# A change to a kernel

A Trainium2 kernel in raw Bass. Each change is traced through the code before it is run; then its result is given, and at the end why.

## The inputs

From the reference program:

~~~python
D_MODEL = 1024
BATCH = 1
SEQ = 512
DEPTH = 1
MEM_LEN = 256
HEAD_DIM = 64
NSA_HEADS = 16
NSA_KV_GROUPS = 4
NSA_HPG = NSA_HEADS // NSA_KV_GROUPS
CMP_LEN = 32
CMP_STRIDE = 16
CMP_HIDDEN = 256
SEL_BLOCK = 64
SEL_TOPK = 8
WINDOW = 512
Q_BLOCK = 128
ROPE_THETA = 500000.0
ROPE_DIM = HEAD_DIM // 4
RNN_WIDTH = D_MODEL
RNN_BLOCKS = 16
RNN_BLOCK_DIM = RNN_WIDTH // RNN_BLOCKS
CONV_WIDTH = 4
RGLRU_C = 8.0
XATTN_HEADS = 4
XATTN_WIDTH = XATTN_HEADS * HEAD_DIM
D_FF = 4 * D_MODEL
N_BRANCHES = 3
RMS_EPS = 1e-6
NSA_Q = NSA_HEADS * HEAD_DIM
NSA_KV = NSA_KV_GROUPS * HEAD_DIM
NSA_GATES = NSA_HEADS * 3
IN_WIDTHS = (NSA_Q, NSA_KV, NSA_KV, NSA_KV, NSA_KV, NSA_KV, NSA_KV, NSA_GATES,
             RNN_WIDTH, RNN_WIDTH, XATTN_WIDTH, N_BRANCHES * D_MODEL)
D_IN = sum(IN_WIDTHS)
DEPTH_2 = 2
SSM_WIDTH = 512
SSM_GROUP = 16
SSM_GROUPS = SSM_WIDTH // SSM_GROUP
SSM_STATE = 64
LOG_DT_MIN = math.log(1e-3)
LOG_DT_MAX = math.log(1e-1)
ATTN_HEADS = 8
D_FF_2 = 2816
def setup_inputs(seed=0):
    out = dict(first_inputs(seed))
    for name, value in second_inputs(seed + 1).items():
        if name != "x":
            out[name + "_2"] = value
    return out
def setup_inputs(seed=0):
    import zlib
    import numpy as np
    out = dict(_drawn_inputs(seed))
    spreads = {}
    factors = {'g_mix': 7.248,
     'cmp_pos_k': 8.0,
     'cmp_pos_v': 28.111,
     'b_rg_a': 8.0,
     'b_rg_i': 8.0,
     'g_mem': 8.0,
     'g_mlp': 2.957,
     'g_final': 2.69,
     'mod_b_2': 2.959,
     'norm_pre_2': 4.381,
     'norm_post_2': 5.799,
     'ssm_a_re_2': 64.0,
     'ssm_a_im_2': 12.371,
     'ssm_log_dt_2': 17.417,
     'ssm_b_re_2': 22.168,
     'ssm_b_im_2': 27.854,
     'ssm_c_re_2': 24.095,
     'ssm_c_im_2': 24.708}
    for name, (base, spread) in spreads.items():
        noise = np.random.default_rng([zlib.crc32(name.encode()), seed]).standard_normal(out[name].shape)
        drawn = base * np.exp(spread * noise) if base else spread * noise
        out[name] = __import__('jax').numpy.asarray(drawn.astype(out[name].dtype))
    for name, factor in factors.items():
        out[name] = (out[name] * factor).astype(out[name].dtype)
    return out
~~~

## The kernel

This version passes the check below. Parts that the changes do not touch are left out, as marked.

~~~python
import itertools
import math
from contextlib import ExitStack
import numpy as np
import concourse.bass as bass
from concourse import mybir
F32 = mybir.dt.float32
F32R = mybir.dt.float32r
BF16 = mybir.dt.bfloat16
ALU = mybir.AluOpType
ACT = mybir.ActivationFunctionType
AX = mybir.AxisListType
NEG = -1e30
EPS = 1e-6
SC = 0.125
# ... lines 16 to 21 left out
    at = 0
# ... lines 23 to 29 left out
NPR = _cols(PR, [("g_mix", 8), ("g_mlp", 8), ("g_final", 8), ("g_mem", 8), ("conv_w", 32), ("conv_b", 8),
                 ("b_a", 8), ("b_i", 8), ("lam", 8), ("mod_b", 144), ("npre", 48), ("npost", 48), ("c", 8),
                 ("fb", 16), ("are", 64), ("aim", 64), ("ldt", 64), ("pos_k", 16), ("pos_v", 16)])
class Done:
    def __init__(self, tag, sem, marks):
        self.tag, self.sem, self.n, self.marks = tag, sem, 0, marks
    def up(self, *names):
        self.n += 1
        for x in names:
            self.marks[x] = (self.tag, self.n)
        return self.sem, 1
# ... lines 41 to 43 left out
    def now(self):
        return self.sem, self.n
# ... lines 46 to 50 left out
        self.m = min(w, 128)
        self.cols = kts * w
SSM_STEPS = [("u", 0)] * 12 + [("h", 0)] + [("f", 0)] * 3 + [
# ... lines 54 to 59 stand in the diff
    S = []
    def add(name, srcs, kts, w, **kw):
        S.append(Stage(name, srcs, kts, w, **kw))
# ... lines 63 to 71 left out
    add("mk", [A["w_mk"]], 8, 256, raw=True, n=256)
# ... lines 73 to 99 left out
    before = None
    for st in S:
        st.b = [b + g for g in range(len(st.srcs))]
        b += len(st.srcs)
        st.o = []
        st.split = []
        st.ahead = []
# ... lines 107 to 112 left out
        st.first = not st.raw and (before is None or before.raw)
        before = st
    for st, nx in zip(S, S[1:] + [None]):
        for g in range(len(st.srcs)):
            more = (st, g + 1) if g + 1 < len(st.srcs) else (nx, 0) if nx is not None and not nx.raw else None
            st.ahead.append(None if st.raw else more)
    return {st.name: st for st in S}, S
def program(nc, A, out, marks_in):
    marks = {}
    ctx = ExitStack()
    with ctx:
        def sb(name, shape, dt=F32):
            return ctx.enter_context(nc.sbuf_tensor(name, shape, dt))
        def sem(name):
            return ctx.enter_context(nc.semaphore(name))
        TE, AC, DV, PO = [Done(x, sem(f"{x}_done"), marks) for x in ("pe", "act", "dve", "pool")]
        dones = {d.tag: d for d in (TE, AC, DV, PO)}
        def at(*name):
            if marks_in is None:
                return TE.sem, 1
            tag, n = marks_in[name]
            return dones[tag].sem, n
        cf = sb("cf", [128, NCF])
        cb_ = sb("cb", [128, NCB], BF16)
        pr = sb("pr", [128, NPR])
        hT = sb("hT", [128, 8, 512])
        XH = sb("XH", [128, 8, 512], F32R)
# ... lines 140 to 150 stand in the diff
        st = sb("st", [128, 80])
        with nc.sbuf_tensor("HH", [128, 8, 512], F32R) as HH, nc.sbuf_tensor("HL", [128, 8, 512], F32R) as HL, \
                nc.sbuf_tensor("YT", [128, 8, 512], F32) as YT:
            pass
        with nc.sbuf_tensor("lower", [128, 4096], F32), nc.sbuf_tensor("GH", [128, 4, 512], F32R) as GH, \
                nc.sbuf_tensor("GL", [128, 4, 512], F32R) as GL:
            pass
        BIG = sb("BIG", [128, 16384])
        banks = [ctx.enter_context(nc.psum_tensor(f"pb{i}", [128, 512], F32)) for i in range(8)]
        w_landed = [sem(f"w_landed{i}") for i in range(3)]
        mod_landed = [sem(f"mod_landed{i}") for i in range(2)]
        const_landed, x_landed, w2_landed, rg_landed, mem_landed, xo_landed = [sem(n) for n in (
# ... lines 163 to 170 stand in the diff
            o, n = CF[name]
            return cf[0:rows, o + a:o + (n if b is None else b)]
        def cbf(name, a=0, b=None, rows=128):
            o, n = CB[name]
            return cb_[0:rows, o + a:o + (n if b is None else b)]
        def p(name, i=0, n=1, rows=128):
            o, _ = PR[name]
            return pr[0:rows, o + i:o + i + n]
        def big(at_, *shape):
            n = math.prod(shape)
            v = BIG[:, at_:at_ + n]
            if len(shape) == 2:
                return v.rearrange("p (a b) -> p a b", a=shape[0])
            return v
        def last_mm(name):
            return at("mm", st_of[name].o[-1][-1])
        qT = big(0, 8, 512)
        ksd = big(4096, 4, 512)
        kwd = big(6144, 4, 512)
        V = big(8192, 4, 512)
        yrnn = big(10240, 8, 512)
        kvd = [big(10240, 4, 512), big(12288, 4, 512)]
        kcT = big(14336 + 256, 124)
        Vc = big(14336 + 384, 4, 64)
        gate = big(14336 + 640, 4, 48)
        hcmp = [big(14336 + 832, 2, 124), big(14336 + 1080, 2, 124)]
        w2s = [big(14336 + 1328, 2, 128), big(14336 + 1584, 2, 64)]
        PcTs = [big(14336 + 832 + 512 * i, 512) for i in range(2)]
        PcS = big(14336 + 1856, 124)
        qx = cf[:, CF["ropeC"][0]:CF["ropeC"][0] + 1024].rearrange("p (a b) -> p a b", a=2)
        XP = [big(4096 + 516 * i, 516) for i in range(2)]
        wrg = big(14336, 2048).rearrange("p (a k n) -> p a k n", a=2, k=8)
        memT = big(6144, 8, 256)
        wxo = big(14336, 4, 512)
        kx = big(5376, 2, 256)
        Vx = big(8192, 2, 256)
        ox = big(8704, 2, 512)
        yx = big(4096, 8, 512)
        ym = yrnn
        csil = cols[:, 0:8]
        sp4, u1, u2, u3, nsp8 = [cols[:, 16 + 8 * i:24 + 8 * i] for i in range(5)]
        def newc(i, n=8):
            return cols[:, 64 + i:64 + i + n]
# ... lines 214 to 228 stand in the diff
        craw = wt
        dmask, ksb, mt2 = mreg[:, 0:512], mreg[:, 512:1024], mreg[:, 1024:2048]
        free0 = CF["ropeC"][0]
        Rr, Ri, Rs = [cf[:, free0 + 288 * i:free0 + 288 * i + 288].rearrange("p (g k) -> p g k", g=32) for i in range(3)]
# ... lines 233 to 238 stand in the diff
            eng.wait_ge(lag_stored, 16 * 8 * (l + 1))
            for x in answer_stored:
                eng.wait_ge(x, 16 * 2 * (l + 1))
        def nsa_unit(n):
# ... lines 243 to 245 left out
            b0 = 64 * (h % 2)
            w = 128 * (i + 1)
            ql = qT[b0:b0 + 64, h // 2, i * 128:(i + 1) * 128]
            br = [(ql, ksd[b0:b0 + 64, g, 0:w], w, True, False, lambda kb: V[:, kb, g * 64:(g + 1) * 64]),
                  (ql, kwd[b0:b0 + 64, g, 0:w], w, True, True, lambda kb: V[:, kb, 256 + g * 64:256 + (g + 1) * 64])]
            return dict(i=i, br=br, b0=b0, dst=ql, gates=gate[:, i, 3 * h + 1:3 * h + 3],
                        extra=(Vc[0:31, g, :], PcTs[n4 % 2][0:31, j * 128:(j + 1) * 128], n4))
        def cross_unit(n):
            h, i = n // 4, n % 4
            b0 = 64 * (h % 2)
# ... lines 256 to 268 stand in the diff
            for d in dones.values():
                if d is not own and (marks_in is None or marks_in[("bar", i, d.tag)][1] > 0):
                    eng.wait_ge(*at("bar", i, d.tag))
# ... lines 272 to 275 left out
        def _(sp):
            sp.dma_start(cf[:, :], A["cf"]).then_inc(const_landed, 16)
            sp.dma_start(BIG[:, 0:NCB], A["cb"]).then_inc(const_landed, 16)
            sp.dma_start(pr[:, :], A["pr"]).then_inc(const_landed, 16)
# ... lines 280 to 309 left out
            for s, g in blocks:
                ahead(s.b[g])
                if s.name == "qx":
# ... lines 313 to 317 left out
                    sp.dma_start(big(14336, 2048), A["w_rg"]).then_inc(rg_landed, 16)
# ... lines 319 to 330 left out
        def _(pe):
# ... lines 332 to 351 left out
            def wide_gemm(s, xh, xl, xw):
                tiles = s.o[0] + s.o[1]
                for t, half in ((0, 0), (1, 0), (0, 1), (1, 1), (2, 1), (3, 1), (2, 0), (3, 0)):
# ... lines 355 to 361 left out
                    for k in range(4):
# ... lines 363 to 365 left out
                        cs, dst, fin = slice(512 * k, 512 * k + 512), banks[o % 2][:, :], not first and k == 3
# ... lines 367 to 380 left out
            def gemm(s, xh, xl=None, xw=None):
# ... lines 382 to 385 left out
                for g, b in enumerate(s.b):
# ... lines 387 to 392 left out
                    for t, o in enumerate(s.o[g]):
                        if o >= 2:
                            pe.wait_ge(*at("ev", o - 2))
                        for k in range(kts):
# ... lines 397 to 399 left out
                            if s.tok:
                                dst, cs = banks[o % 2][:, 0:w], slice(k * w, (k + 1) * w)
# ... lines 402 to 408 left out
                            else:
                                dst, cs = banks[o % 2][0:s.m, 0:n], slice(k * w + t * 128, k * w + t * 128 + s.m)
# ... lines 411 to 423 left out
            def run(s, xh, xl=None, xw=None, after=None):
                for whole in gemm(s, xh, xl, xw):
                    if whole:
                        if after is not None:
                            after()
                        tick()
# ... lines 430 to 459 left out
                                                p_tile(n, j)[:, kb * 128:(kb + 1) * 128], c("ident"))
                    x.then_inc(*TE.up(("turn", kind, n, j)))
            def values(kind, n, u):
                b0 = u["b0"]
# ... lines 464 to 478 left out
            def attend(kind, units, between=None, job=None):
                for n, u in enumerate(units):
                    if between is not None:
                        between(n)
                    scores(kind, n, u)
                    if n >= 2:
                        values(kind, n - 2, units[n - 2])
                    if n >= 1:
                        turn(kind, n - 1, units[n - 1])
                    tick()
                    if job is not None:
                        next(job, None)
                n = len(units)
                values(kind, n - 2, units[n - 2])
                turn(kind, n - 1, units[n - 1])
                values(kind, n - 1, units[n - 1])
# ... lines 495 to 548 left out
            def cmp_scores(n):
# ... lines 550 to 554 left out
                for j in (0, 2, 1, 3):
                    h = 4 * g + j
                    b0 = 64 * (h % 2)
# ... lines 558 to 571 left out
                    x = nc.tensor.transpose(banks[2][0:31, j * 128:(j + 1) * 128], PcS[:, j * 31:(j + 1) * 31], c("ident"))
# ... lines 573 to 588 left out
            def gates(j):
# ... lines 590 to 666 left out
            def ffn(l, f):
# ... lines 668 to 670 left out
                extra = ssm_build(l) if f == 0 else iter(())
# ... lines 672 to 692 left out
            def turn_u(l, ft):
                pe.wait_ge(*at("ev", st_of[("u", l)].o[1][1]))
                if ft > 0:
                    pe.wait_ge(*at("u8", l, ft - 1))
                if ft == 0:
                    pe.wait_ge(perm_landed, 16)
# ... lines 699 to 703 left out
                x.then_inc(*TE.up(("ssm_a", l, ft)))
# ... lines 705 to 732 left out
            def turn_y(l, ft):
                for half in range(2):
                    pe.wait_ge(*at("ty", l, ft, half))
                if ft > 0:
                    pe.wait_ge(*at("gy", l, ft - 1))
# ... lines 738 to 743 stand in the diff
                pre(r)
                jobs = {"u": gemm(st_of[("u", l)], XH, XL, xw(r)), "f": gemm(st_of[("f", l)], XH, XL),
                        "v": gemm(st_of[("mv", l)], XH, XL)}
                for what, ft in SSM_STEPS:
                    if what in jobs:
                        next(jobs[what])
                    elif what == "a":
                        turn_u(l, ft)
                    elif what == "b":
                        drive(l, ft)
                    elif what == "c":
                        answer(l, ft)
                    elif what == "d":
                        turn_y(l, ft)
                tiles = itertools.count()
                def turn_f():
                    tile = next(tiles)
                    if tile == 0:
                        pe.wait_ge(*at("f_in", l))
                        for t in range(4):
                            x = nc.tensor.transpose(banks[4][:, 8 * t:8 * t + 8], tmps[6][0:8, t * 128:(t + 1) * 128],
                                                    c("ident")[0:8, 0:8])
                        x.then_inc(*TE.up(("f_out", l)))
                    if tile == 8:
                        pe.wait_ge(*at("log_f", l))
                        for t in range(4):
# ... lines 770 to 782 stand in the diff
                post(r)
                ffn(l, 1)
        @block.scalar
        def _(act):
# ... lines 787 to 791 left out
            act.wait_ge(*AC.now())
            actf(u1, u1, ACT.Exp, scale=-1.0).then_inc(*AC.up(("lam_exp",)))
            def hi(s, g):
# ... lines 795 to 798 left out
                actf(whl[i % 2][0][:, 0:s.cols], wslots[b % 3][:, 0:s.cols], ACT.Copy).then_inc(*AC.up(("hi", b)))
            def evict(s, fn, ahead=True):
# ... lines 801 to 811 left out
            def run(s, fn):
                for _ in evict(s, fn):
                    pass
# ... lines 815 to 823 left out
            def root(r, n, bank=3, done=None):
                act.wait_ge(*(done or at("sq_mm", r, 7)))
                actf(rcol[:, 0:n // 128], banks[bank][:, 0:n // 128], ACT.Sqrt, bias=c("eps")).then_inc(*AC.up(("root", r)))
                act.wait_ge(*at("spread", r))
                act.wait_ge(*at("rst_old", r))
                actf(rst[:, 0:n], banks[4][:, 0:n], ACT.Copy).then_inc(*AC.up(("rst", r)))
            def high(r, k, x, dst, *free):
                for f in free:
                    act.wait_ge(*f)
                actf(dst[:, k, :], x, ACT.Copy).then_inc(*AC.up(("xh", r, k)))
# ... lines 834 to 838 left out
            def copy_to(dst):
                def fn(j, o, bank):
                    act.wait_ge(*at("mm", o))
                    actf(dst(j), bank[:, 0:dst(j).shape[-1]], ACT.Copy).then_inc(*AC.up(("ev", o)))
# ... lines 843 to 848 left out
            def rope_in(first, scale):
                def fn(j, o, bank):
                    r = first + j
                    act.wait_ge(*at("mm", o))
                    if r >= 2:
                        act.wait_ge(*at("rope_out", r - 2))
                    actf(tmps[2 * (r % 2)][:, :], bank[:, :], ACT.Copy, scale=scale).then_inc(
                        *AC.up(("ev", o), ("rope_in", r)))
# ... lines 857 to 880 left out
            def soft(kind, n, u):
# ... lines 882 to 884 left out
                for j, (ql, kr, w, masked, pad, vf) in enumerate(u["br"]):
# ... lines 886 to 888 left out
                    actf(p_tile(n, j)[:, 0:w], banks[3 + j][:, 0:w], ACT.Exp, bias=base[:, j:j + 1],
                         accum_out=base[:, 4 + j:5 + j]).then_inc(*AC.up(("exp", kind, n, j)))
# ... lines 891 to 902 left out
            def attend(kind, units, between=None, job=None):
                for n, u in enumerate(units):
                    if between is not None:
                        between(n)
                    soft(kind, n, u)
                    if n >= 2:
                        result(kind, n - 2, units[n - 2])
                    if n >= 1:
                        turned(kind, n - 1, units[n - 1])
                    if job is not None:
                        next(job, None)
                n = len(units)
                result(kind, n - 2, units[n - 2])
                turned(kind, n - 1, units[n - 1])
                result(kind, n - 1, units[n - 1])
# ... lines 918 to 1109 left out
            def ffn(l, f, before):
# ... lines 1111 to 1113 left out
                extra = ssm_build(l) if f == 0 else iter(())
# ... lines 1115 to 1137 left out
            for l in range(2):
# ... lines 1139 to 1141 left out
                def u_out(at_, o, bank):
# ... lines 1143 to 1145 left out
                    actf(ut[:, :, at_, :], bank[:, :].rearrange("p (g n) -> p g n", g=32), ACT.Copy).then_inc(*AC.up(("ev", o)))
                def f_out(j, o, bank):
                    act.wait_ge(*at("mm", o))
                    actf(tmps[6][0:8, :], bank[0:8, :], ACT.Copy).then_inc(*AC.up(("ev", o), ("f_in", l)))
                jobs = {"u": evict(st_of[("u", l)], u_out), "f": evict(st_of[("f", l)], f_out),
                        "v": evict(st_of[("mv", l)], copy_to(lambda j: Vt[:, j, :]), ahead=False)}
                for what, ft in SSM_STEPS:
                    if what in jobs:
                        next(jobs[what])
                    elif what == "a":
                        act.wait_ge(*at("ssm_a", l, ft))
                        actf(U8[:, ft, :], banks[2][:, :], ACT.Copy).then_inc(*AC.up(("u8", l, ft)))
# ... lines 1158 to 1161 left out
                    elif what == "c":
                        for half in range(2):
# ... lines 1164 to 1166 left out
                            actf(ty[:, :, 64 * half:64 * half + 64].rearrange("p j (g n) -> p j g n", g=4),
                                 banks[5 + half][0:64, :].rearrange("p (g j n) -> p j g n", g=4, j=8), ACT.Copy).then_inc(
                                *AC.up(("ty", l, ft, half)))
                    elif what == "d":
                        gy = tmps[4 + ft % 2]
                        act.wait_ge(*at("ssm_d", l, ft))
                        if ft >= 2:
                            act.wait_ge(*at("gl", l, "y", ft - 2))
                        actf(gy[:, :].rearrange("p (c j) -> p c j", j=8), banks[7][:, :].rearrange("p (j c) -> p c j", j=8),
                             ACT.Gelu_apprx_tanh).then_inc(*AC.up(("gy", l, ft)))
                        act.wait_ge(*AC.now())
                        actf(GH[:, ft, :], gy[:, :], ACT.Copy).then_inc(*AC.up(("gh", l, "y", ft)))
                def glu_out(at_, o, bank):
                    j = 2 * (at_ // 4) + at_ % 2
                    act.wait_ge(*at("mm", o))
                    if at_ % 4 < 2:
                        if j >= 2:
                            act.wait_ge(*at("glu", l, j - 2))
                        actf(tmps[j % 2][:, :], bank[:, :], ACT.Copy).then_inc(*AC.up(("ev", o)))
                    else:
                        actf(ya[:, j, :], bank[:, :], ACT.Sigmoid).then_inc(*AC.up(("ev", o), ("glu_gate", l, j)))
                tiles = 0
                for whole in evict(st_of[("glu", l)], glu_out, ahead=False):
                    tiles += whole
                    if whole and tiles == 3:
                        act.wait_ge(*at("f_x", l))
# ... lines 1193 to 1215 stand in the diff
                    if at_ >= 4:
                        act.wait_ge(*at("gated2", l, at_ - 4))
                    actf(tmps[at_ % 4][:, :], bank[:, :], ACT.Sigmoid).then_inc(*AC.up(("ev", o), ("mg_gate", l, at_)))
# ... lines 1219 to 1222 left out
                def mo_out(j, o, bank):
                    act.wait_ge(*at("mm", o))
                    actf(Y[:, j, :], bank[:, :], ACT.Copy).then_inc(*AC.up(("ev", o)))
                    y_square(r, j, AC.now())
# ... lines 1227 to 1230 left out
        def _(dve):
            v = nc.vector
            tt, ts, stt = v.tensor_tensor, v.tensor_scalar, v.scalar_tensor_tensor
# ... lines 1234 to 1237 left out
            def own():
                dve.wait_ge(*DV.now())
            def log1p_tail(o, a, b, d):
                ts(b, a, 2.0, None, ALU.add).then_inc(*DV.up())
# ... lines 1242 to 1248 left out
                ts(o, b, 1.0 / 15, 1.0 / 13, ALU.mult, ALU.add).then_inc(*DV.up())
                for i in (11, 9, 7, 5, 3, 1):
# ... lines 1251 to 1253 left out
                    ts(o, d, 1.0 / i, None, ALU.add).then_inc(*DV.up())
# ... lines 1255 to 1257 left out
                ts(o, o, 2.0, None, ALU.mult).then_inc(*DV.up())
# ... lines 1259 to 1261 left out
            ts(u1, p("lam", 0, 8), -1.0, 0.0, ALU.mult, ALU.max).then_inc(*DV.up())
# ... lines 1263 to 1288 left out
            def lo(s, g):
                b, i = s.b[g], s.split[g]
                dve.wait_ge(*at("hi", b))
                h, low = whl[i % 2]
# ... lines 1293 to 1307 left out
            def run(s, fn=None):
                for whole in evict(s, fn):
                    if whole:
                        tick()
# ... lines 1312 to 1335 left out
            def k_out(r):
                rope(r, 512, r % 2, c("ropeS"))
                dst = (ksd, kwd)[r // 2]
# ... lines 1339 to 1395 left out
            def scale(kind, n, u):
# ... lines 1397 to 1417 left out
            def attend(kind, units, between=None, job=None):
                for n, u in enumerate(units):
                    if between is not None:
                        between(n)
                    top(kind, n, u)
                    if n >= 1 and len(u["br"]) > 1:
                        turned(kind, n - 1, units[n - 1])
                    scale(kind, n, u)
                    tick()
                    if job is not None:
                        next(job, None)
                if len(u["br"]) > 1:
                    turned(kind, n, u)
# ... lines 1431 to 1547 left out
            def pre(r):
# ... lines 1549 to 1556 left out
                def low(k):
# ... lines 1558 to 1567 left out
            def post(r, res):
# ... lines 1569 to 1575 left out
                def pair(k):
# ... lines 1577 to 1590 left out
            def ssm_build(l):
# ... lines 1592 to 1703 left out
                X, Z = g32(craw[:, 0:512]), g32(craw[:, 512:1024])
# ... lines 1705 to 1806 left out
            def ffn(l, f):
# ... lines 1808 to 1810 left out
                extra = ssm_build(l) if f == 0 else iter(())
# ... lines 1812 to 1831 left out
            for l in range(2):
# ... lines 1833 to 1838 left out
                for what, ft in SSM_STEPS:
# ... lines 1840 to 1845 left out
                    elif what == "b":
# ... lines 1847 to 1865 left out
                            dve.wait_ge(*at("ssm_zero", l))
                        old = [x.rearrange("p (g c) -> p g c", g=8) for x in (S8[ft % 2], R[0], R[2])]
# ... lines 1868 to 1873 stand in the diff
                       p("fb", 8 * l, 8).unsqueeze(1).to_broadcast([128, 4, 8]), ALU.add).then_inc(*DV.up(("f_x", l)))
                    yield
                    yield
                    dve.wait_ge(*at("f_exp", l))
                    log1p_tail(newc(128, 32), newc(32, 32), newc(64, 32), newc(96, 32))
                    yield
                    stt(out=fx, in0=fx, scalar=0.0, in1=newc(128, 32), op0=ALU.min, op1=ALU.subtract).then_inc(
# ... lines 1881 to 1883 left out
                    dve.wait_ge(*at("f_turn", l))
                    own()
# ... lines 1886 to 1911 stand in the diff
                        j = at_ // 2
                        dve.wait_ge(*at("mg_gate", l, at_))
# ... lines 1914 to 1920 left out
        def _(pool):
            gp = nc.gpsimd
            tt = gp.tensor_tensor
            pool.wait_ge(const_landed, 48)
            def own():
                pool.wait_ge(*PO.now())
            def low(r, k, x, *free):
# ... lines 1928 to 1930 left out
                tt(XL[:, k, :], x, XH[:, k, :].bitcast(F32), ALU.subtract).then_inc(*PO.up(("xl", r, k)))
            def rope_c(r, n, t, C):
# ... lines 1933 to 1935 left out
                tt(tmps[t + 1][:, 0:n], tmps[t][:, 0:n], C, ALU.mult).then_inc(*PO.up(("rope_c", r)))
# ... lines 1937 to 1940 left out
            barrier(PO, pool, "proj")
            rope_c("kc", 124, 0, c("cmpC"))
            barrier(PO, pool, "cmp")
            for n in range(64):
# ... lines 1945 to 1947 left out
                gp.tensor_scalar(p_tile(n, 1)[:, 0:w], p_tile(n, 1)[:, 0:w], st[:, 16 * (n % 4) + 13:16 * (n % 4) + 14], None,
                                 ALU.mult).then_inc(*PO.up(("scaled", "nsa", n, 1)))
            barrier(PO, pool, "nsa")
            for j in range(8):
# ... lines 1952 to 1954 left out
                tt(t2[:, :], t2[:, :], tmps[j % 2][:, :], ALU.mult).then_inc(*PO.up())
                own()
                pool.wait_ge(*at("mult", j))
                tt(t2[:, :], t2[:, :], t1[:, :], ALU.mult).then_inc(*PO.up(("gx", j)))
# ... lines 1959 to 1993 left out
            barrier(PO, pool, "mlp")
            barrier(PO, pool, "final")
            def post(r):
                for k in (0, 2, 4, 6):
                    pool.wait_ge(*at("y_scaled", r, k))
                    tt(hT[:, k, :], hT[:, k, :], Y[:, k, :], ALU.add).then_inc(*PO.up(("h_new", r, k)))
# ... lines 2000 to 2014 left out
            for l in range(2):
# ... lines 2016 to 2020 left out
                for i in range(2):
                    gp.memset(S8[i].rearrange("p (g c) -> p g c", g=8)[:, :, 0:1], 0.0).then_inc(*PO.up(("ssm_zero", l)))
                for ft in range(4):
                    rt = rtab[:, ft, :].rearrange("p (g c) -> p g c", g=8)
                    gp.tensor_copy(rt[:, :, 1:64], r8[:, 8 * ft:8 * ft + 8].unsqueeze(2).to_broadcast([128, 8, 63])).then_inc(
                        *PO.up())
                    gp.memset(rt[:, :, 0:1], 0.0).then_inc(*PO.up())
                own()
                for what, ft in SSM_STEPS:
                    if what == "b":
                        R = [tmps[k][:, :] for k in range(4)]
                        pool.wait_ge(*at("rotated", l, ft, 0))
                        tt(R[0], R[0], R[1], ALU.add).then_inc(*PO.up(("turned", l, ft, 0)))
                        pool.wait_ge(*at("rotated", l, ft, 1))
                        tt(R[2], R[2], R[3], ALU.subtract).then_inc(*PO.up(("turned", l, ft, 1)))
                    elif what == "d":
                        pool.wait_ge(*at("gh", l, "y", ft))
                        tt(GL[:, ft, :], tmps[4 + ft % 2][:, :], GH[:, ft, :].bitcast(F32), ALU.subtract).then_inc(
                            *PO.up(("gl", l, "y", ft)))
# ... lines 2040 to 2053 stand in the diff
                        *PO.up(("gated2", l, 2 * j + 1)))
                    own()
                    pool.wait_ge(*at("gated2", l, 2 * j))
                    tt(mg[:, j, :], ya[:, j, :], yb[:, j, :], ALU.add).then_inc(*PO.up(("mg", l, j)))
                for k in range(8):
                    low(("mg", l), k, mg[:, k, :])
# ... lines 2060 to 2062 left out
            PO.note(("bar", "end", "pool"))
    return marks
def _consts():
# ... lines 2066 to 2069 left out
    put("ident", np.eye(128))
# ... lines 2071 to 2080 left out
        S = np.zeros((128, len(pos)), np.float32)
# ... lines 2082 to 2086 left out
    C, S = rope(np.arange(512))
    put("ropeC", C)
    put("ropeS", S)
    C, S = rope(np.arange(NCMP) * 16 + 31)
# ... lines 2091 to 2123 left out
def _layout(I):
# ... lines 2125 to 2127 left out
    pr = np.zeros((128, NPR), np.float32)
# ... lines 2129 to 2167 left out
    k2 = f("w_cmp_k2")[0].reshape(2, 128, 64).transpose(1, 0, 2)
# ... lines 2169 to 2176 left out
    mk = f("w_mem_kv")[0]
# ... lines 2178 to 2189 left out
    S = lambda fn: np.stack([fn(l) for l in range(2)])
# ... lines 2191 to 2229 left out
~~~

## The check

Each version is built for the chip and then run in the instruction-level simulator with its race detector on. The run must end, and the outputs must be finite and agree with the reference within bounds. A version can fail by a data race, a semaphore race, a deadlock, NaN or inf, wrong values, a read of memory that it has not written, or a refusal by the build. The simulator fills memory that was never written with NaN and refuses most reads of bytes that still belong to an earlier tile.

## Change 1, to the kernel above

~~~diff
--- before.py
+++ after.py
@@ -54,6 +54,8 @@
     ("a", 0), ("a", 1), ("b", 0), ("v", 0), ("v", 0), ("b", 1), ("v", 0), ("a", 2), ("v", 0), ("v", 0), ("c", 0), ("v", 0),
     ("b", 2), ("v", 0), ("d", 0), ("c", 1), ("v", 0), ("a", 3), ("b", 3), ("v", 0), ("d", 1), ("v", 0), ("v", 0), ("c", 2),
     ("d", 2), ("g", 0), ("c", 3), ("v", 0), ("d", 3)]
+FOX_STEPS = [("s", m) for m in range(8)] + [("f", 0)] + [("s", m) for m in range(8, 12)] + [("r", 0)] + [
+    ("s", m) for m in range(12, 16)] + [("f", 1)] + [("t", n) for n in range(3)] + [("r", 1)] + [("t", n) for n in range(3, 18)]
 SSM_LOADS = [("si", 0), ("si", 1), "v", ("so", 0), ("si", 2), ("si", 3), ("so", 1), ("so", 2), ("so", 3)]
 BUILD_A, BUILD_K, BUILD_B, BUILD_T = 16, 33, 34, 45
 def plan(A, ssm_in, ssm_out):
@@ -140,11 +142,16 @@
         XL = sb("XL", [128, 8, 512], F32R)
         wslots = [sb(f"w{i}", [128, 2048]) for i in range(3)]
         whl = [(sb(f"wh{i}", [128, 2048], F32R), sb(f"wl{i}", [128, 2048], F32R)) for i in range(2)]
+        with nc.sbuf_tensor("rows0", [128, 512], F32R) as rows0, nc.sbuf_tensor("rows1", [128, 512], F32R) as rows1, \
+                nc.sbuf_tensor("pick", [128, 8, 128], F32R) as pick:
+            pass
         mreg = sb("mreg", [128, 2304])
         mslots = [mreg[:, 768 * i:768 * i + 768] for i in range(2)]
         macc = mreg[:, 1536:2304]
         modc = [sb(f"modc{i}", [128, 24]) for i in range(6)]
         tmps = [sb(f"tmp{i}", [128, 512]) for i in range(7)]
+        with nc.sbuf_tensor("crow", [128, 512], F32R) as crow:
+            pass
         rst = sb("rst", [128, 512])
         rcol = sb("rcol", [128, 4])
         cols = sb("cols", [128, 400])
@@ -163,8 +170,8 @@
             "const_landed", "x_landed", "w2_landed", "rg_landed", "mem_landed", "xo_landed")]
         zero_stored, drive_stored, lag_stored = [sem(n) for n in ("zero_stored", "drive_stored", "lag_stored")]
         answer_stored = [sem(f"answer_stored{i}") for i in range(2)]
-        perm_landed, ssm_landed, forget_landed, out_landed = [sem(n) for n in (
-            "perm_landed", "ssm_landed", "forget_landed", "out_landed")]
+        perm_landed, ssm_landed, out_landed = [sem(n) for n in (
+            "perm_landed", "ssm_landed", "out_landed")]
         ssm_in, ssm_out = [nc.dram_tensor(n, (2, 4, 128, 2048), F32, kind="Internal").ap() for n in ("ssm_in", "ssm_out")]
         st_of, stages = plan(A, ssm_in, ssm_out)
         def c(name, a=0, b=None, rows=128):
@@ -214,15 +221,14 @@
         Y = YT[:, :, :]
         Vt = big(0, 4, 512)
         rtab = big(2048, 4, 512)
-        qA = big(8192, 8, 512)
-        kA = big(4096, 8, 512)
+        q2 = big(8192, 4, 512)
+        k2 = big(10240, 4, 512)
         U8 = big(8192, 4, 512)
         S8 = [big(10240 + 512 * i, 512) for i in range(2)]
         ty = BIG[0:64, 11264:12288].rearrange("p (j n) -> p j n", j=8)
         cosT, sinT = big(12288, 2048), big(14336, 2048)
         ut = mreg[:, 0:2048].rearrange("p (g t n) -> p g t n", g=32, t=4)
         ya = big(12288, 8, 512)
-        ao = big(2048, 4, 512)
         yb = big(8192, 8, 512)
         mg = big(4096, 8, 512)
         braw, wt, ccat, cx, mt1 = big(12288, 1024), big(13312, 1024), big(14336, 512), big(14848, 512), big(15360, 1024)
@@ -233,6 +239,13 @@
         krp, kip, skr, ski = [cf[:, free0 + 864 + 32 * i:free0 + 896 + 32 * i] for i in range(4)]
         perm = cf[:, free0 + 992:free0 + 1120]
         r8 = newc(176, 32)
+        rows = [rows0, rows1]
+        ncol, sh, lns = newc(32, 32), newc(64, 32), newc(96, 32)
+        nmx, sums = st[:, 0:32], st[:, 32:64]
+        def fox_bank(l, pr):
+            return banks[(st_of[("ao", l)].o[0][0] + pr) % 2]
+        def stat(pr, i, par):
+            return 16 * (pr // 2) + 4 * i + 2 * (pr % 2) + par
         def ssm_stored(eng, l):
             eng.wait_ge(zero_stored, 16 * 7 * (l + 1))
             eng.wait_ge(drive_stored, 16 * 4 * (l + 1))
@@ -256,13 +269,6 @@
             br = [(qx[b0:b0 + 64, h // 2, i * 128:(i + 1) * 128], kx[b0:b0 + 64, h // 2, :], 256, False, False,
                    lambda kb: Vx[:, kb, h * 64:(h + 1) * 64])]
             return dict(i=i, br=br, b0=b0, dst=ox[b0:b0 + 64, h // 2, i * 128:(i + 1) * 128], gates=None, extra=None)
-        def fox_unit(n):
-            i, h = n // 8, n % 8
-            b0 = 64 * (h % 2)
-            w = 128 * (i + 1)
-            br = [(qA[0:66, h, i * 128:(i + 1) * 128], kA[0:66, h, 0:w], w, True, False,
-                   lambda kb: Vt[:, kb, h * 64:(h + 1) * 64])]
-            return dict(i=i, br=br, b0=b0, dst=ao[b0:b0 + 64, h // 2, i * 128:(i + 1) * 128], gates=None, extra=None)
         def barrier(own, eng, i):
             own.note(("bar", i, own.tag))
             eng.wait_ge(*own.now())
@@ -738,6 +744,61 @@
                 for j in range(8):
                     x = nc.tensor.transpose(banks[7][:, j * 64:(j + 1) * 64], ty[:, 7 - j, :], c("ident")[0:64, 0:64])
                 x.then_inc(*TE.up(("ssm_d", l, ft)))
+            def row_scores(l, m):
+                pr, i = m // 4, m % 4
+                w = 128 * (i + 1)
+                if i == 0:
+                    pe.wait_ge(*at("ev", st_of[("mq", l)].o[pr // 2][pr % 2]))
+                    pe.wait_ge(*at("ev", st_of[("mk", l)].o[pr // 2][pr % 2]))
+                if m == 0:
+                    pe.wait_ge(*at("crow", l))
+                    pe.wait_ge(*at("ncol", l))
+                pair = [banks[2 + 2 * (m % 3) + par] for par in range(2)]
+                if m >= 3:
+                    pe.wait_ge(*at("row_sum", l, m - 3, 1))
+                for par in range(2):
+                    mm(pair[par][:, 0:w], q2[64 * par:64 * par + 64, pr, i * 128:(i + 1) * 128],
+                       k2[64 * par:64 * par + 64, pr, 0:w], start=True, stop=False)
+                for par in range(2):
+                    mm(pair[par][:, 0:w], pick[64 * par:64 * par + 40, 2 * pr + par, :], crow[64 * par:64 * par + 40, 0:w],
+                       start=False, stop=False)
+                for par in range(2):
+                    mm(pair[par][:, w - 128:w], cbf("ident"), cbf("causal"), start=False, stop=True).then_inc(
+                        *TE.up(("row_scores", l, m, par)))
+            def turn_rows(l, half):
+                pe.wait_ge(*at("shift", l, half))
+                for i in range(4):
+                    x = nc.tensor.transpose(fox_bank(l, half)[0:4, i * 128:(i + 1) * 128],
+                                            sh[:, 16 * half + 4 * i:16 * half + 4 * i + 4], c("ident"))
+                x.then_inc(*TE.up(("rows_turn", l, half)))
+            def key_scores(l, n):
+                pr, kb = n // 4, n % 4
+                q0 = 128 * kb
+                pair = [banks[2 + 2 * (n % 3) + par] for par in range(2)]
+                if kb == 0 and pr % 2 == 0:
+                    pe.wait_ge(*at("rows_low", l, pr // 2))
+                pe.wait_ge(*(at("weights", l, n - 3, 1) if n >= 3 else at("row_sum", l, (15, 13, 14)[n], 1)))
+                for par in range(2):
+                    mm(pair[par][:, q0:512], k2[64 * par:64 * par + 64, pr, q0:q0 + 128], q2[64 * par:64 * par + 64, pr, q0:512],
+                       start=True, stop=False)
+                for par in range(2):
+                    mm(pair[par][:, q0:512], pick[64 * par:64 * par + 40, 2 * (pr % 2) + par, :],
+                       rows[pr // 2][64 * par:64 * par + 40, q0:512], start=False, stop=False)
+                for par in range(2):
+                    mm(pair[par][:, q0:q0 + 128], cbf("causal"), cbf("ident"), start=False, stop=True).then_inc(
+                        *TE.up(("key_scores", l, n, par)))
+            def key_values(l, n):
+                pr, kb = n // 4, n % 4
+                if n == 4:
+                    pe.wait_ge(*at("rows_low", l, 1))
+                if kb == 0 and pr >= 2:
+                    pe.wait_ge(*at("gl", l, "a", pr - 2))
+                pe.wait_ge(*at("weights", l, n, 1))
+                for par in range(2):
+                    h = 2 * pr + par
+                    x = mm(fox_bank(l, pr)[64 * par:64 * par + 64, 128 * kb:512], Vt[:, kb, h * 64:h * 64 + 64],
+                           tmps[2 * (n % 2) + par][:, 128 * kb:512], start=kb == 0, stop=kb == 3)
+                x.then_inc(*TE.up(("key_values", l, n)))
             for l in range(2):
                 ffn(l, 0)
                 r = (l, 1)
@@ -770,13 +831,24 @@
                             x = nc.tensor.transpose(banks[3][0:8, t * 128:(t + 1) * 128], newc(8 * t, 8), c("ident"))
                         x.then_inc(*TE.up(("f_turn", l)))
                 run(st_of[("glu", l)], GH, GL, lambda k: at("gl", l, "y", k), turn_f)
-                barrier(TE, pe, ("glu", l))
                 run(st_of[("mq", l)], XH, XL)
+                pe.wait_ge(*at("cum", l))
+                for t in range(4):
+                    x = nc.tensor.transpose(banks[4][:, 8 * t:8 * t + 8], tmps[6][0:8, t * 128:(t + 1) * 128],
+                                            c("ident")[0:8, 0:8])
+                x.then_inc(*TE.up(("cum_turn", l)))
                 run(st_of[("mk", l)], XH, XL)
-                pe.wait_ge(forget_landed, 16 * 16 * (l + 1))
-                barrier(TE, pe, ("qkv", l))
-                attend(("fox", l), [fox_unit(n) for n in range(32)])
-                barrier(TE, pe, ("fox", l))
+                for what, n in FOX_STEPS:
+                    if what == "s":
+                        row_scores(l, n)
+                    elif what == "r":
+                        turn_rows(l, n)
+                    elif what == "t":
+                        if n < 16:
+                            key_scores(l, n)
+                        if 1 <= n < 17:
+                            key_values(l, n - 1)
+                pe.wait_ge(*at("gl", l, "a", 2))
                 run(st_of[("ao", l)], GH, GL, lambda k: at("gl", l, "a", k))
                 run(st_of[("mg", l)], XH, XL)
                 run(st_of[("mo", l)], XH, XL, xw(("mg", l)))
@@ -1193,23 +1265,54 @@
                         actf(newc(32, 32), newc(0, 32), ACT.Abs).then_inc(*AC.up())
                         act.wait_ge(*AC.now())
                         actf(newc(32, 32), newc(32, 32), ACT.Exp, scale=-1.0).then_inc(*AC.up(("f_exp", l)))
-                barrier(AC, act, ("glu", l))
-                act.wait_ge(*at("aug_ones", l))
-                for h in range(8):
-                    act.dma_start(qA[65:66, h, :], tmps[5][h:h + 1, :]).then_inc(forget_landed, 16)
-                    act.dma_start(kA[64:65, h, :], tmps[6][h:h + 1, :]).then_inc(forget_landed, 16)
-                def half(dst, scale):
+                def copy_scaled(dst, scale):
                     def fn(j, o, bank):
                         act.wait_ge(*at("mm", o))
-                        actf(dst[0:64, 2 * j, :], bank[0:64, :], ACT.Copy, scale=scale).then_inc(*AC.up(("half", o)))
+                        actf(dst[:, j, :], bank[:, :], ACT.Copy, scale=scale).then_inc(*AC.up(("ev", o)))
                     return fn
-                run(st_of[("mq", l)], half(qA, SC))
-                run(st_of[("mk", l)], half(kA, 1.0))
-                barrier(AC, act, ("qkv", l))
-                attend(("fox", l), [fox_unit(n) for n in range(32)])
-                barrier(AC, act, ("fox", l))
-                for k in range(4):
-                    actf(GH[:, k, :], ao[:, k, :], ACT.Copy).then_inc(*AC.up(("gh", l, "a", k)))
+                run(st_of[("mq", l)], copy_scaled(q2, SC))
+                act.wait_ge(*at("cum", l))
+                for par in range(2):
+                    actf(crow[64 * par:64 * par + 8, :], tmps[6][0:8, :], ACT.Copy).then_inc(*AC.up(("crow_high", l, par)))
+                act.wait_ge(*at("cum_turn", l))
+                actf(ncol, banks[4][:, 0:32], ACT.Copy).then_inc(*AC.up(("ncol", l)))
+                run(st_of[("mk", l)], copy_scaled(k2, 1.0))
+                for what, n in FOX_STEPS:
+                    if what == "s":
+                        pr, i = n // 4, n % 4
+                        w = 128 * (i + 1)
+                        for par in range(2):
+                            x = stat(pr, i, par)
+                            act.wait_ge(*at("row_max", l, n, par))
+                            if n > 0:
+                                act.wait_ge(*at("row_sum", l, n - 1, par))
+                            actf(tmps[4 + par][:, 0:w], banks[2 + 2 * (n % 3) + par][:, 0:w], ACT.Exp, bias=nmx[:, x:x + 1],
+                                 accum_out=sums[:, x:x + 1]).then_inc(*AC.up(("row_sum", l, n, par)))
+                    elif what == "f":
+                        act.wait_ge(*AC.now())
+                        actf(lns[:, 16 * n:16 * n + 16], sums[:, 16 * n:16 * n + 16], ACT.Ln).then_inc(*AC.up(("ln", l, n)))
+                    elif what == "r":
+                        act.wait_ge(*at("rows_turn", l, n))
+                        for par in range(2):
+                            actf(rows[n][64 * par:64 * par + 4, :], fox_bank(l, n)[0:4, :], ACT.Copy).then_inc(
+                                *AC.up(("rows_high", l, n, par)))
+                    elif what == "t":
+                        if n < 16:
+                            pr, kb = n // 4, n % 4
+                            q0 = 128 * kb
+                            for par in range(2):
+                                act.wait_ge(*at("key_scores", l, n, par))
+                                if n == 0:
+                                    act.wait_ge(*at("glu", l, 7))
+                                if n >= 2:
+                                    act.wait_ge(*at("key_values", l, n - 2))
+                                x = 8 * kb + 2 * pr + par
+                                actf(tmps[2 * (n % 2) + par][:, q0:512], banks[2 + 2 * (n % 3) + par][:, q0:512], ACT.Exp,
+                                     bias=ncol[:, x:x + 1]).then_inc(*AC.up(("weights", l, n, par)))
+                        if n >= 5 and n % 4 == 1:
+                            pr = n // 4 - 1
+                            act.wait_ge(*at("key_values", l, 4 * pr + 3))
+                            actf(GH[:, pr, :], fox_bank(l, pr)[:, :], ACT.Copy).then_inc(*AC.up(("gh", l, "a", pr)))
                 run(st_of[("ao", l)], copy_to(lambda j: yb[:, j, :]))
                 def mg_out(at_, o, bank):
                     act.wait_ge(*at("mm", o))
@@ -1868,6 +1971,14 @@
                         tt(old[0][:, :, 1:64], old[1][:, :, 0:63], old[2][:, :, 0:63], ALU.subtract).then_inc(
                             *DV.up(("ssm_s", l, ft)))
                 def forget_steps():
+                    dve.wait_ge(*at("ssm_a", l, 3))
+                    for low in (0, 64):
+                        tt(pick[low:low + 40, :, :], c("ident")[low:low + 40, low:low + 8].unsqueeze(2).to_broadcast([40, 8, 128]),
+                           c("ident")[low:low + 40, low + 32:low + 40].unsqueeze(2).to_broadcast([40, 8, 128]), ALU.add).then_inc(
+                            *DV.up())
+                    for x in (rows0, rows1, crow):
+                        ts(x[0:104, :].rearrange("p (a b) -> p a b", a=4), c("ident")[0:104, :].unsqueeze(1).to_broadcast(
+                            [104, 4, 128]), 0.0, None, ALU.mult).then_inc(*DV.up(("rows_zero", l)))
                     yield
                     dve.wait_ge(*at("f_out", l))
                     tt(fx.rearrange("p (a b) -> p a b", a=4), banks[4][:, 0:32].rearrange("p (a b) -> p a b", a=4),
@@ -1886,26 +1997,42 @@
                     v.tensor_tensor_scan(tmps[5][0:8, :], c("one", rows=8).to_broadcast([8, 512]), banks[3][0:8, :], 0.0,
                                          ALU.mult, ALU.add).then_inc(*DV.up())
                     own()
-                    ts(tmps[6][0:8, :], tmps[5][0:8, :], -1.0, None, ALU.mult).then_inc(*DV.up())
+                    ts(tmps[6][0:8, :], tmps[5][0:8, :], -1.0, None, ALU.mult).then_inc(*DV.up(("cum", l)))
                     yield
                 steps = forget_steps()
                 for whole in evict(st_of[("glu", l)], None, ahead=False):
                     if whole:
                         next(steps, None)
-                barrier(DV, dve, ("glu", l))
-                def half(dst, scale):
-                    def fn(j, o, bank):
-                        dve.wait_ge(*at("half", o))
-                        ts(dst[0:64, 2 * j + 1, :], bank[64:128, :], scale, None, ALU.mult).then_inc(*DV.up(("ev", o)))
-                    return fn
-                run(st_of[("mq", l)], half(qA, SC))
-                run(st_of[("mk", l)], half(kA, 1.0))
-                barrier(DV, dve, ("qkv", l))
-                attend(("fox", l), [fox_unit(n) for n in range(32)])
-                barrier(DV, dve, ("fox", l))
-                for k in (0, 2):
-                    dve.wait_ge(*at("gh", l, "a", k))
-                    tt(GL[:, k, :], ao[:, k, :], GH[:, k, :].bitcast(F32), ALU.subtract).then_inc(*DV.up(("gl", l, "a", k)))
+                run(st_of[("mq", l)])
+                dve.wait_ge(*at("crow_high", l, 1))
+                for par in range(2):
+                    tt(crow[64 * par + 32:64 * par + 40, :], tmps[6][0:8, :], crow[0:8, :].bitcast(F32),
+                       ALU.subtract).then_inc(*DV.up(("crow", l)))
+                run(st_of[("mk", l)])
+                for what, n in FOX_STEPS:
+                    if what == "s":
+                        pr, i = n // 4, n % 4
+                        w = 128 * (i + 1)
+                        for par in range(2):
+                            x = stat(pr, i, par)
+                            dve.wait_ge(*at("row_scores", l, n, par))
+                            v.tensor_reduce(nmx[:, x:x + 1], banks[2 + 2 * (n % 3) + par][:, 0:w], AX.X, ALU.max,
+                                            negate=True).then_inc(*DV.up(("row_max", l, n, par)))
+                    elif what == "f":
+                        dve.wait_ge(*at("ln", l, n))
+                        own()
+                        tt(sh[:, 16 * n:16 * n + 16], nmx[:, 16 * n:16 * n + 16], lns[:, 16 * n:16 * n + 16],
+                           ALU.subtract).then_inc(*DV.up(("shift", l, n)))
+                    elif what == "r":
+                        dve.wait_ge(*at("rows_high", l, n, 1))
+                        for par in range(2):
+                            tt(rows[n][64 * par + 32:64 * par + 36, :], fox_bank(l, n)[0:4, :], rows[n][0:4, :].bitcast(F32),
+                               ALU.subtract).then_inc(*DV.up(("rows_low", l, n)))
+                    elif what == "t" and n >= 5 and n % 4 == 1:
+                        pr = n // 4 - 1
+                        dve.wait_ge(*at("gh", l, "a", pr))
+                        tt(GL[:, pr, :], fox_bank(l, pr)[:, :], GH[:, pr, :].bitcast(F32), ALU.subtract).then_inc(
+                            *DV.up(("gl", l, "a", pr)))
                 run(st_of[("ao", l)])
                 def mg_out(at_, o, bank):
                     if at_ % 2 == 0:
@@ -2040,14 +2167,6 @@
                 for j in range(8):
                     pool.wait_ge(*at("glu_gate", l, j))
                     tt(ya[:, j, :], ya[:, j, :], tmps[j % 2][:, :], ALU.mult).then_inc(*PO.up(("glu", l, j)))
-                barrier(PO, pool, ("glu", l))
-                gp.memset(qA[64:66, :, :], 1.0).then_inc(*PO.up())
-                gp.memset(kA[64:66, :, :], 1.0).then_inc(*PO.up(("aug_ones", l)))
-                barrier(PO, pool, ("qkv", l))
-                barrier(PO, pool, ("fox", l))
-                for k in (1, 3):
-                    pool.wait_ge(*at("gh", l, "a", k))
-                    tt(GL[:, k, :], ao[:, k, :], GH[:, k, :].bitcast(F32), ALU.subtract).then_inc(*PO.up(("gl", l, "a", k)))
                 for j in range(8):
                     pool.wait_ge(*at("mg_gate", l, 2 * j + 1))
                     tt(yb[:, j, :], yb[:, j, :], tmps[(2 * j + 1) % 4][:, :], ALU.mult).then_inc(
~~~

### Trace

1. Hunks in order.
- `FOX_STEPS`: 16 "s", 2 "f", 2 "r", 18 "t" steps.
- `rows0`, `rows1`, `pick` are allocated and released before `mreg`; `crow` likewise before `rst`.
- `forget_landed` goes.
- `qA`, `kA`, `ao` go; `q2` is BIG 8192–10240 and `k2` is 10240–12288.
- New names over `cols` and `st`: `ncol`, `sh`, `lns`, `nmx`, `sums`; helpers `fox_bank`, `stat`.
- `fox_unit` goes.
- PE gains `row_scores`, `turn_rows`, `key_scores`, `key_values`, `cum_turn`, and loses three barriers.
- ACT gains `copy_scaled`, `crow_high`, `ncol` and the FOX loop.
- DVE zeroes rows, builds `pick`, subtracts low parts, reduces maxima.
- Pool loses memsets, barriers and its GL share.

2. Overlays. `rows0` 2048 B + `rows1` 2048 B + `pick` 4096 B = 8192 B, inside the 9216 B of `mreg`; they cover mreg words 0–2048, exactly `ut`. `crow` is 2048 B, the size of `rst`. No net growth. Is `ut` still being read when DVE writes? `dve.wait_ge(*at("ssm_a", l, 3))` follows the last `turn_u`, the transposes that feed U8. `rst` was consumed to make XH and XL, which the u GEMM needed before any `ssm_a`. Both overlays are free by then.

3. Initialisation. The matmuls read partitions 0–39 and 64–103. `pick[low:low+40]` covers both ranges; `x[0:104, :]` zeroes all three row buffers over 0–103. The ident column slices for low=64 are 64:72 and 96:104, inside 128. No unwritten byte is read. `pick[k, c]` is 1 for k=c or k=32+c, which matches high rows at 0 and low rows at 32.

4. Operand legality. The subtract into `crow[64*par+32:...]` has SBUF inputs `tmps[6][0:8]` and `crow[0:8]`, both in quadrant 0. The `rows` subtract has one PSUM input and one SBUF input. The two ident inputs of `pick` start in the same quadrant. ACT moves partition 0 to 64 with 8 partitions. K=40 at partition 64 stays within rows 64–103. F32R operands are written as F32R tensors. All stand.

5. BIG. GH is 4096–6144 and GL 6144–8192 (after `lower`). `kA` used to overlap them, hence the glu barrier; `q2` and `k2` do not. They overlay U8, S8 and ty, whose last readers are PE `answer` and `turn_y`. ACT writes `q2` only after `at("mm", o)` of mq, issued later on PE, and matmuls complete in program order. `ya` at 12288 is untouched. `yb` overlays q2/k2 only after ao matmuls, later than `key_scores`.

6. Cumsum hand-off. DVE marks `cum`; PE turns tmps[6] into bank 4 after it. The older bank 4 content was read by DVE for `fx` before `cum`. ACT copies to `ncol` = newc 32–64, last used by `log1p_tail`, also before `cum`. newc 64–128 stays below r8 at 176. Order for a cycle: PE mq → cum → mk; ACT mq → crow_high → ncol → mk; DVE mq → crow → mk. DVE's `cum` comes in the glu steps, before its mq, so no circle forms.

7. Row scores. m=0 uses banks 2,3; bank 3 was last read by the scan before `cum`, and bank 2 by ACT before `ncol`. m=1 and m=2 use banks 4–7, whose ACT reads (`ty`, `gy`) precede `ncol`, except in bank 4, which the `ncol` copy itself reads. m=3 waits `row_sum` 0; m=15 waits 12. Each wait on par 1 covers par 0, ACT being FIFO. DVE reads a bank, then ACT after `row_max`, so no collision. ACT's `tmps[4+par]`: the scan wrote tmps[5] on DVE before `row_max`; Pool's `gl` "y" reads precede the glu GEMM. Repeats wait `row_sum n-1`.

8. Statistics. `stat(1,2,1)` = 0+8+2+1 = 11; `turn_rows(0)` takes columns 8:12 for i=2, so row 3; `key_scores` picks 2·1+1 = 3. For pr=3, stat lies in 16–32 and f1 comes after s15. f0 after s7 has all of pr 0 and 1. ACT waits its own count before Ln; DVE calls `own()` before `shift`.

9. Mathematics. The row pass gives q·k − c_j, its max and sum; shift = −max − ln(sum). The key pass gives k·q + shift_i with bias `ncol` −c_j: normalised weights. c_i cancels. The mask is causal as rhs in the row pass, and causal as lhsT with ident in the key pass, which transposes it onto q0:q0+128. Queries before q0 are omitted. Correct, provided "causal" is one 128-wide block; its definition is left out.

10. Key-pass banks. n=0,1,2 wait for `row_sum` 15, 13, 14: 15%3=0, 13%3=1, 14%3=2. Matched. n≥3 waits `weights` n-3. ACT's tmps[0..1] at n=0 wait `glu` 7, Pool's last use; n=2 waits `key_values` 0, which PE issues at t1. At t5 PE issues `key_scores` 5 (needs weights 2) and `key_values` 4. No circle.

11. Could `fox_bank` collide with another use? `turn_rows(0)` takes parity 0, after `shift` 0, itself after ACT's mk evictions. `key_values` 0 follows `rows_low` 0 through `key_scores` 0. `turn_rows(1)` comes after t2, while pr 0 holds the other bank. n=4 waits `rows_low` 1. n=8 waits `gl` "a" 0, made at step 5; n=12 waits `gl` 1, made at step 9. Evictions fall at 5, 9, 13, 17, giving pr 0..3. ao's first tile waits `gl` 2; its k=3 needs `gl` 3 before the second tile takes the other bank.

12. Written bits. `start=kb==0` covers all 512 columns in each half's own two quadrants; later kb add into subranges. In the scores, each bank has its own start. The pair's two row tiles write different banks, so the row-tile rule holds. Some columns never get a `stop`; the Trainium skill says `last_mm` has no observable effect on hardware.

13. Removed waits. `ya` and `tmps` in the mg phase: ACT's wait for `glu` 7 passes to DVE and Pool through `mg_gate`. The next layer's use of `mreg` and `rst` follows mo matmuls. Dropped ticks are equal on PE and DVE (32 each); the tick body is left out. `pr` becomes a local name, while `p()` keeps its own closure. The `negate` argument cannot be checked against the printed lines.

14. Weighing: no fault was met. The riskiest access is `rows`/`pick` over `ut`, closed by the `ssm_a` 3 wait; next is the reuse of `fox_bank`, closed by the `rows_low` and `gl` waits. The remaining doubt sits in left-out helpers. The forecast is a pass.

Verdict before the run: it passes the check (chance of passing: 77 in 100).

### Result

The version passed the check. It also gave the right result on a Trainium2 chip.

## Why change 1 passed

A near version failed with a data race:

~~~text
PsumBankConflict: PSUM bank conflict (core 0): PE WRITE(pb1) and the earlier Activation READ(pb1) both use PSUM bank 1, partitions 0-31, and nothing orders them: the earlier instruction is Activation instruction #1029 and engine PE is only synchronized with Activation instructions through #1027.
Prior Instruction I-20782 : ACT Activation out=[dt.float32r@rows1_set+32768:[[512, 4], [1, 512]]] in=[dt.float32@pb1_set:[[512, 4], [1, 512]], 0, 1, 0] func=ActivationFunctionType.Copy  update:S[act_done]++1
[cut]
~~~

From that version to this one (the hunks that bear on the fault; 7 others are left out):

~~~diff
--- before.py
+++ after.py
@@ -56,5 +56,5 @@
     ("d", 2), ("g", 0), ("c", 3), ("v", 0), ("d", 3)]
 FOX_STEPS = [("s", m) for m in range(8)] + [("f", 0)] + [("s", m) for m in range(8, 12)] + [("r", 0)] + [
-    ("s", m) for m in range(12, 16)] + [("f", 1)] + [("t", n) for n in range(5)] + [("r", 1)] + [("t", n) for n in range(5, 18)]
+    ("s", m) for m in range(12, 16)] + [("f", 1)] + [("t", n) for n in range(3)] + [("r", 1)] + [("t", n) for n in range(3, 18)]
 SSM_LOADS = [("si", 0), ("si", 1), "v", ("so", 0), ("si", 2), ("si", 3), ("so", 1), ("so", 2), ("so", 3)]
 BUILD_A, BUILD_K, BUILD_B, BUILD_T = 16, 33, 34, 45
@@ -788,4 +790,6 @@
             def key_values(l, n):
                 pr, kb = n // 4, n % 4
+                if n == 4:
+                    pe.wait_ge(*at("rows_low", l, 1))
                 if kb == 0 and pr >= 2:
                     pe.wait_ge(*at("gl", l, "a", pr - 2))
~~~

The easiest place to break is the two `fox_bank` PSUM banks. `turn_rows(l, 1)` writes bank parity 1, ACT and DVE read it for `rows_high` and `rows_low`, and `key_values` 4 then overwrites it with `start=kb == 0`.

The near version had no wait between them. It placed `("r", 1)` after `t` 0 to 4, so ACT issued `weights` 4 before the two `rows_high` copies. The wait of `key_values` 4 on `weights` 4 therefore did not cover those copies. The message fits: ACT #1029 copies pb1 into `rows1`, and PE is synchronised only through #1027. The PE instruction is not named, but `key_values` 4 makes the next PE write to that bank after `turn_rows(l, 1)`, and its wait on `weights` 4 ends two ACT instructions before the second `rows_high` copy, as #1027 and #1029 do.

Here `if n == 4: pe.wait_ge(*at("rows_low", l, 1))` closes it, because DVE's `rows_low` follows `at("rows_high", l, n, 1)`. Moving `("r", 1)` after `t` 2 also puts both ACT copies ahead of `weights` 4, but DVE's reads of the bank are covered only by the new wait.

The handover to `ao` is held by `pe.wait_ge(*at("gl", l, "a", 2))`, since the first `ao` tile takes the bank of `pr` 2.

The deciding rule is in the Trainium skill's PSUM page and in the message: accesses by two engines to one bank and quadrant must be ordered.

The trace in hindsight. The forecast was right. Step 11 decided it: "n=4 waits `rows_low` 1" is the line the near version lacked, and the `gl` "a" 2 wait closes the handover to `ao`. The trace did not note that DVE's reads depend on the `rows_low` wait alone.

Recounted: `row_sum` 15, 13, 14 belong to bank pairs 0, 1, 2, and evictions fall at `t` 5, 9, 13, 17.

Steps 2 and 13 rested partly on left-out lines (other users of `mreg` and `rst`, the tick body), step 9 on the unseen "causal" block, and step 13 on `negate`. The simulator pass settles these for the checker. The separate chip run shows a right result there, not that every ordering is proved.

To carry over. When a PSUM bank briefly carries a transposed side result between accumulations, check that the next matmul into it waits for the last reader on each engine. Recheck this when a step moves in the schedule, since an existing wait may cover the reader only in one order.
